# A change to a kernel

A Trainium2 kernel in Tile. Each change is traced through the code before it is run; then its result is given, and at the end why.

## The inputs

From the reference program:

~~~python
D_MODEL = 1024
BATCH = 1
SEQ = 256
DEPTH = 2
CHUNK = 128
RET_HEADS = 4
RET_DK = 128
RET_DV = 256
RET_QK_W = RET_HEADS * RET_DK
RET_V_W = RET_HEADS * RET_DV
DN_HEADS = 8
DN_DK = 128
DN_DV = 128
DN_QK_W = DN_HEADS * DN_DK
DN_V_W = DN_HEADS * DN_DV
CONV_K = 5
D_FF = 4 * D_MODEL
N_BRANCH = 2
ROPE_THETA = 10000.0
EPS = 1e-6
COL_SIZES = (RET_QK_W, RET_QK_W, RET_V_W, RET_V_W,
             DN_QK_W, DN_QK_W, DN_V_W, DN_V_W,
             2 * DN_HEADS, 2 * DN_HEADS, N_BRANCH * D_MODEL)
IN_COLS = 2 * RET_QK_W + 2 * RET_V_W + 2 * DN_QK_W + 2 * DN_V_W + 4 * DN_HEADS + N_BRANCH * D_MODEL
kernel_name = 'hybrid_retention_gated_deltanet_encoder'
_drawn_inputs = setup_inputs
def setup_inputs(seed: int = 0) -> dict:
    key = jax.random.key(seed)
    ks = jax.random.split(key, 16)
    f32 = jnp.float32
    def dense(k, shape, fan_in):
        return jax.random.normal(k, shape, f32) * fan_in ** -0.5
    def gain(k, shape):
        return 1.0 + 0.02 * jax.random.normal(k, shape, f32)
    x = jax.random.normal(ks[0], (BATCH, SEQ, D_MODEL), f32)
    norm1_g = gain(ks[1], (DEPTH, D_MODEL))
    w_in = dense(ks[2], (DEPTH, D_MODEL, IN_COLS), D_MODEL)
    conv_w = dense(ks[3], (DEPTH, CONV_K, 2 * DN_QK_W + DN_V_W), CONV_K)
    a_log = jnp.log(jax.random.uniform(ks[4], (DEPTH, 2, DN_HEADS), f32, 1.0, 16.0))
    dt = jnp.exp(jax.random.uniform(ks[5], (DEPTH, 2, DN_HEADS), f32, math.log(1e-3), math.log(1e-1)))
    dt_bias = dt + jnp.log(-jnp.expm1(-dt))
    ret_gn_g = gain(ks[6], (DEPTH, RET_V_W))
    dn_norm_g = gain(ks[7], (DEPTH, DN_DV))
    w_proj_ret = dense(ks[8], (DEPTH, RET_V_W, D_MODEL), RET_V_W)
    w_proj_dn = dense(ks[9], (DEPTH, DN_V_W, D_MODEL), DN_V_W)
    w_out = dense(ks[10], (DEPTH, D_MODEL, D_MODEL), D_MODEL)
    norm2_g = gain(ks[11], (DEPTH, D_MODEL))
    w_ff1 = dense(ks[12], (DEPTH, D_MODEL, D_FF), D_MODEL)
    w_ff2 = dense(ks[13], (DEPTH, D_FF, D_MODEL), D_FF)
    final_g = gain(ks[14], (D_MODEL,))
    return {'x': x, 'norm1_g': norm1_g, 'w_in': w_in, 'conv_w': conv_w, 'a_log': a_log,
            'dt_bias': dt_bias, 'ret_gn_g': ret_gn_g, 'dn_norm_g': dn_norm_g,
            'w_proj_ret': w_proj_ret, 'w_proj_dn': w_proj_dn, 'w_out': w_out,
            'norm2_g': norm2_g, 'w_ff1': w_ff1, 'w_ff2': w_ff2, 'final_g': final_g}
def setup_inputs(seed=0):
    import zlib
    import numpy as np
    out = dict(_drawn_inputs(seed))
    spreads = {}
    factors = {'ret_gn_g': 6.597, 'dn_norm_g': 6.834, 'final_g': 2.858}
    for name, (base, spread) in spreads.items():
        noise = np.random.default_rng([zlib.crc32(name.encode()), seed]).standard_normal(out[name].shape)
        drawn = base * np.exp(spread * noise) if base else spread * noise
        out[name] = jnp.asarray(drawn.astype(out[name].dtype))
    for name, factor in factors.items():
        out[name] = (out[name] * factor).astype(out[name].dtype)
    return out
~~~

## The kernel

This version passes the check below. Parts that the changes do not touch are left out, as marked.

~~~python
import math
from contextlib import ExitStack
import concourse.bass as bass
import concourse.tile as tile
from concourse import mybir
from concourse._compat import with_exitstack
F32 = mybir.dt.float32
F32R = mybir.dt.float32r
AF = mybir.ActivationFunctionType
ALU = mybir.AluOpType
AX = mybir.AxisListType
P = 128
D = 1024
S = 256
DEPTH = 2
NT = S // P
KT = D // P
DFF = 4096
RH, RDV = 4, 256
DH = 8
HH = 4
CK = 5
EPS = 1e-6
O_RQ, O_RK, O_RV, O_RG = 0, 512, 1024, 2048
# ... lines 25 to 35 stand in the diff
        return c.enter_context(tc.tile_pool(name=name, bufs=bufs, **kw))
    cst = pool("cst", 1)
    wp = pool("wp", 3)
    hp = pool("hp", 1)
# ... lines 40 to 46 stand in the diff
        nc.sync.dma_start(xh[j], x[:, 512 * j:512 * (j + 1)].rearrange("(t p) c -> p t c", p=P))
        if j == 0:
            nc.scalar.dma_start(cc[:, :C_COS], consts[:, :C_COS])
    ident = cc[:, C_ID:C_ID + P]
# ... lines 51 to 65 stand in the diff
    nega = cst.tile([P, DEPTH * 16], F32, tag="nega", name="nega")
    nc.scalar.dma_start(dtb, dt_bias.rearrange("l d h -> (l d h)").partition_broadcast(P))
    nc.scalar.dma_start(nega, a_log.rearrange("l d h -> (l d h)").partition_broadcast(P))
    nc.scalar.dma_start(cc[:, C_COS:], consts[:, C_COS:])
# ... lines 70 to 77 left out
    ps = aux.tile([P, 512], F32, tag="aux", name="ps_g")
    T.transpose(ps[:, :50], rows, ident[:50, :50])
    V.tensor_copy(gT, ps[:, :50])
    cw = []
    for l in range(DEPTH):
        t = cst.tile([P, CK * 24], F32, tag=f"cw{l}", name=f"cw{l}")
        ps = aux.tile([P, 512], F32, tag="aux", name="ps_cw")
# ... lines 85 to 90 stand in the diff
        G.tensor_tensor(o, i, mh[:, :n], ALU.pow)
    def rms(nm):
# ... lines 93 to 99 stand in the diff
        V.tensor_scalar(r, r, 1.0 / D, EPS, ALU.mult, ALU.add)
        powm(r, r, NT)
        return r
    def tsplit(src, scale, dst_hi, dst_lo, nm):
        for j in range(2):
            for q in range(2):
                ps = aux.tile([P, 2, S], F32, tag="aux", name="pst" + nm)
# ... lines 107 to 110 left out
                for i in range(2):
                    k = 4 * j + 2 * q + i
                    s = scale(k)
                    hi, lo = dst_hi[j][:, 2 * q + i, :], dst_lo[j][:, 2 * q + i, :]
                    A.activation(hi, ps[:, i, :], AF.Copy, scale=s)
                    V.scalar_tensor_tensor(lo, ps[:, i, :], s, hi.bitcast(F32), ALU.mult, ALU.subtract)
    def split(raw, n, shape_to):
        hi = wp.tile([P, 1024], F32R, tag="whi", name="whi")
        lo = wp.tile([P, 1024], F32R, tag="wlo", name="wlo")
        hv, lv = shape_to(hi), shape_to(lo)
# ... lines 121 to 168 stand in the diff
    hT_hi, hT_lo = None, None
    for l in range(DEPTH):
        mctx = ctx.enter_context(ExitStack())
        mx = pool(f"mx{l}", 1, None, mctx)
        dl = pool(f"dl{l}", 1, None, mctx)
        D64 = dl.tile([P, 8, 64], F32, tag="D64", name="D64")
        G.memset(D64, 0.0)
        hT_hi, hT_lo = halves("hTh", hp, "hTh"), halves("hTl", hp, "hTl")
        tsplit(xh, lambda k: gT[:, l * 8 + k:l * 8 + k + 1], hT_hi, hT_lo, "n1")
        r1 = rms("1")
        rh1 = sm.tile([P, NT], F32, tag="rh1", name="rh1")
        V.tensor_scalar(rh1, r1, 0.5, None, ALU.mult)
        ps = aux.tile([P, 512], F32, tag="aux", name="ps_rb")
        for t in range(NT):
            T.matmul(ps[:, t * P:(t + 1) * P], lhsT=r1[:, t:t + 1].broadcast_to([P, P]), rhs=ident,
                     start=True, stop=True)
        rbc = sm.tile([P, S], F32, tag="rbc", name="rbc", bufs=1)
        A.activation(rbc, ps[:, :S], AF.Copy)
        wl_ = w_in[l]
# ... lines 188 to 194 stand in the diff
            for k in range(KT):
                a, b = hT_hi[k // 4][:, k % 4, :], hT_lo[k // 4][:, k % 4, :]
                T.matmul(ps, lhsT=wh[:, k, :], rhs=a, start=k == 0, stop=False)
                T.matmul(ps, lhsT=wh[:, k, :], rhs=b, start=False, stop=False)
                T.matmul(ps, lhsT=wlo[:, k, :], rhs=a, start=False, stop=k == KT - 1)
            abT = sm.tile([32, S], F32, tag="abT", name="abT", bufs=1)
            A.activation(abT, ps[:32, :], AF.Copy)
# ... lines 202 to 212 stand in the diff
            V.reciprocal(beta, beta)
            ad = s16("ad")
            V.tensor_tensor(ad, ab[:, :, 16:32],
                            dtb[:, 16 * l:16 * l + 16].unsqueeze(1).broadcast_to([P, NT, 16]), ALU.add)
# ... lines 217 to 236 left out
            pg = aux.tile([P, 512], F32, tag="aux", name="ps_gc")
# ... lines 238 to 240 left out
            gc = s16("gc")
            for d in range(2):
                V.tensor_copy(gc[:, :, 8 * d:8 * d + 8], pv[:, d, :, 8 * d:8 * d + 8])
            egc, etot, nege = s16("egc"), s16("etot"), s16("nege")
            A.activation(egc, gc, AF.Exp)
            V.tensor_scalar(nege, egc, -1.0, None, ALU.mult)
            V.tensor_tensor(etot, pv[:, 2], gc, ALU.subtract)
            A.activation(etot, etot, AF.Exp)
# ... lines 249 to 286 stand in the diff
                        for c in range(NT):
                            T.transpose(pt[:, e, c, :], kq[i][:, e, kind, c * P:(c + 1) * P], ident)
                    if kind == 0:
                        for c in range(NT):
                            A.activation(ktok[:, c, 2 * i:2 * i + 2, :], pt[:, :, c, :], AF.Copy)
                    sq = sm.tile([P, 4, P], F32, tag="junk", name="sq")
                    A.activation(sq, pt.rearrange("p e c j -> p (e c) j"), AF.Square)
# ... lines 294 to 299 left out
            irk = sm.tile([P, NT, HH], F32, tag="irk", name="irk")
            V.tensor_tensor(irk, ssq[:, 0], rk, ALU.mult)
            rq = sm.tile([P, NT, HH], F32, tag="rq", name="rq")
            V.tensor_scalar(rq, rs[:, 1], 1.0 / math.sqrt(P), None, ALU.mult)
            sA = sm.tile([P, 2, NT, HH], F32, tag="sA", name="sA")
            for d in range(2):
# ... lines 306 to 312 stand in the diff
                for e in range(2):
                    vc = aa[e]
                    A.activation(vc, vc, AF.Silu)
                    for c in range(NT):
                        T.transpose(pt[:, e, c, :], vc[:, c * P:(c + 1) * P], ident)
# ... lines 318 to 339 stand in the diff
                sg = 1 if d == 0 else -1
                G.affine_select(ev, ev, pattern=[[0, 8], [sg, P]], base=0, channel_multiplier=-sg,
                                compare_op=ALU.is_ge, fill=0.0)
# ... lines 343 to 349 stand in the diff
                        for e in range(2):
                            h = 2 * i + e
                            V.scalar_tensor_tensor(Am[d][:, c, h, :], ps[:, e, 0, :], sA[:, d, c, h:h + 1],
# ... lines 353 to 416 stand in the diff
                             start=True, stop=True)
                for f in range(2):
# ... lines 419 to 483 stand in the diff
            V.tensor_tensor(sso, sso, q["rq"], ALU.mult)
            V.tensor_tensor(sso, sso, q["rq"], ALU.mult)
            V.tensor_scalar(sso, sso, 1.0 / P, EPS, ALU.mult, ALU.add)
            powm(f.rearrange("p c h -> p (c h)"), sso.rearrange("p c h -> p (c h)"), 8)
            V.tensor_tensor(f, f, q["rq"], ALU.mult)
            odt[hf], odf[hf] = od, f
# ... lines 490 to 495 stand in the diff
                t_ = mx.tile([P, RH, S], F32, tag=f"ra{kind}", name=f"rT{kind}")
                for t in range(NT):
# ... lines 498 to 509 stand in the diff
                        for t in range(NT):
                            T.transpose(pt[:, e, t * P:(t + 1) * P],
                                        u[:, t, (2 * i + e) * P:(2 * i + e + 1) * P], ident)
                    A.activation(t_[:, 2 * i:2 * i + 2, :], pt, AF.Copy)
                qk.append(t_)
# ... lines 515 to 520 stand in the diff
                    A.activation(t_[:, t, :], ps[t], AF.Copy, scale=r1[:, t:t + 1])
# ... lines 522 to 527 stand in the diff
                    A.activation(g_[:, t, :], ps[t], AF.Silu, scale=r1[:, t:t + 1])
                sT = mx.tile([P, 2, NT, S], F32, tag="tB", name="sT")
                for e in range(2):
                    h = 2 * j + e
                    ps = aux.tile([P, NT, S], F32, tag="aux", name="ps_st")
                    for m in range(NT):
                        T.matmul(ps[:, m], lhsT=kT[:, h, m * P:(m + 1) * P], rhs=qT[:, h, :], start=True, stop=True)
                    for m in range(NT):
                        V.tensor_tensor(sT[:, e, m, :], ps[:, m], gam[:, h, P - m * P:P - m * P + S], ALU.mult)
                for t in range(NT):
                    ps = aux.tile([P, 2, RDV], F32, tag="aux", name="ps_ro")
# ... lines 539 to 549 left out
                    V.tensor_scalar(rr, mv[:, :, 1], EPS, None, ALU.add)
                    powm(rr, rr, 2)
                    V.scalar_tensor_tensor(nb, mv[:, :, 0], -1.0, rr, ALU.mult, ALU.mult)
                    on = sm.tile([P, 2, RDV], F32, tag="junk", name="on")
                    for e in range(2):
                        A.activation(on[:, e, :], ps[:, e], AF.Identity, scale=rr[:, e:e + 1], bias=nb[:, e:e + 1])
                    gv = g_[:, t, :].rearrange("p (e d) -> p e d", e=2)
# ... lines 557 to 568 stand in the diff
            return hi, lo
        yTh, yTl = ra_pair("yr")
        tsplit(yr, lambda k: gT[:, 32 + 8 * l + k:33 + 8 * l + k], yTh, yTl, "yr")
        mA = [mx.tile([P, NT, 512], F32, tag=f"sg{j}", name=f"mA{j}") for j in range(2)]
        for j in range(2):
            ps = tok_chunk(wl_[:, O_GA + 512 * j:O_GA + 512 * (j + 1)], hT_hi, hT_lo, KT, "ga")
            for t in range(NT):
                A.activation(mA[j][:, t, :], ps[t], AF.Tanh, scale=rh1[:, t:t + 1])
# ... lines 577 to 585 stand in the diff
                    V.scalar_tensor_tensor(odt[j][:, t, h, :], odt[j][:, t, h, :], odf[j][:, t, h:h + 1],
                                           z_[:, t, h * P:(h + 1) * P], ALU.mult, ALU.mult)
        yTh, yTl = ra_pair("yd")
# ... lines 589 to 602 stand in the diff
            ps = tok_chunk(w_out[l][:, 512 * j:512 * (j + 1)], mTh, mTl, KT, "wo")
            for t in range(NT):
                V.tensor_tensor(xh[j][:, t, :], ps[t], xh[j][:, t, :], ALU.add)
        mctx.close()
        fctx = ctx.enter_context(ExitStack())
        ff = pool(f"ff{l}", 1, None, fctx)
        hT_hi, hT_lo = halves("hTh", hp, "h2h"), halves("hTl", hp, "h2l")
        tsplit(xh, lambda k: gT[:, 16 + l * 8 + k:17 + l * 8 + k], hT_hi, hT_lo, "n2")
        r2 = rms("2")
        rr2 = sm.tile([P, NT], F32, tag="rr2", name="rr2")
        V.tensor_tensor(rr2, r2, r2, ALU.mult)
# ... lines 614 to 620 stand in the diff
                z2 = ff.tile([P, S], F32, tag="fz2", name="fz2", bufs=3)
                A.activation(z, ps[e], AF.Relu)
                G.tensor_tensor(z2, z, z, ALU.mult)
                hi = fh[k // 4][:, k % 4, :]
                A.activation(hi, z2, AF.Copy)
                V.tensor_tensor(fl[k // 4][:, k % 4, :], z2, hi.bitcast(F32), ALU.subtract)
# ... lines 627 to 641 left out
def _consts():
    import numpy as np
    f = np.float32
    c = np.zeros((P, C_END), f)
    p = np.arange(P)
    c[:, C_ID:C_ID + P] = np.eye(P, dtype=f)
    c[:, C_TF:C_TF + P] = p[:, None] <= p[None, :]
    c[:, C_TB:C_TB + P] = p[:, None] >= p[None, :]
    c[:, C_ONE:C_ONE + P] = 1.0
    inv = (f(10000.0) ** (-np.arange(64, dtype=f) / f(64))).astype(f)
# ... lines 652 to 659 stand in the diff
        c[:, C_GAM + 384 * h:C_GAM + 384 * (h + 1)] = \
            np.exp(lg * np.abs(s[None, :] - P - p[:, None])) / math.sqrt(P)
    return c
_INS = ['x', 'norm1_g', 'w_in', 'conv_w', 'a_log', 'dt_bias', 'ret_gn_g', 'dn_norm_g',
        'w_proj_ret', 'w_proj_dn', 'w_out', 'norm2_g', 'w_ff1', 'w_ff2', 'final_g']
def kernel(**inputs):
# ... lines 666 to 672 left out
    for name in _INS:
        a = _np.ascontiguousarray(inputs[name])
        if name == 'x':
            a = a.reshape(S, D)
        arrays[f"in_{name}_dram"] = a
        args.append(nc.dram_tensor(f"in_{name}_dram", a.shape, _mybir.dt.from_np(a.dtype), kind="ExternalInput").ap())
# ... lines 679 to 685 stand in the diff
~~~

## The check

Each version is built for the chip and then run in the instruction-level simulator with its race detector on. The run must end, and the outputs must be finite and agree with the reference within bounds. A version can fail by a data race, a semaphore race, a deadlock, NaN or inf, wrong values, a read of memory that it has not written, or a refusal by the build. The simulator fills memory that was never written with NaN and refuses most reads of bytes that still belong to an earlier tile. Tile gives a tile its slot at its first write; tiles of one tag take their slots in the order in which the code first writes them, while other ready work may be reordered; a deadlock over slots is found when the kernel is built.

## Change 1, to the kernel above

~~~diff
--- before.py
+++ after.py
@@ -25,11 +25,13 @@
 O_DQ, O_DK, O_DV, O_DZ = 3072, 4096, 5120, 6144
 O_DB = 7168
 O_GA, O_GB = 7200, 8224
-C_ID, C_TF, C_TB, C_ONE, C_COS, C_SIN, C_GAM, C_END = 0, 128, 256, 384, 512, 768, 1024, 2560
+C_ID, C_TF, C_TB, C_ONE, C_COS, C_SIN, C_GAM, C_END = 0, 128, 256, 384, 512, 640, 768, 2304
 @with_exitstack
 def tile_trunk(ctx, tc, x, norm1_g, w_in, conv_w, a_log, dt_bias, ret_gn_g, dn_norm_g,
                w_proj_ret, w_proj_dn, w_out, norm2_g, w_ff1, w_ff2, final_g, consts, out):
     nc = tc.nc
+    DQ = nc.sync
+    CV = 4
     V, A, G, T = nc.vector, nc.scalar, nc.gpsimd, nc.tensor
     def pool(name, bufs, space=None, c=ctx):
         kw = {} if space is None else {"space": space}
@@ -40,7 +42,8 @@
     sm = pool("sm", 2)
     dr = pool("dr", 2, bass.MemoryType.DRAM)
     acc = pool("acc", 4, bass.MemoryType.PSUM)
-    aux = pool("aux", 4, bass.MemoryType.PSUM)
+    aux = pool("aux", 2, bass.MemoryType.PSUM)
+    dps = pool("dps", 2, bass.MemoryType.PSUM)
     xh = [hp.tile([P, NT, 512], F32, tag=f"x{j}", name=f"x{j}") for j in range(2)]
     cc = cst.tile([P, C_END], F32, tag="cc", name="cc")
     for j in range(2):
@@ -51,15 +54,17 @@
     trif = cc[:, C_TF:C_TF + P]
     trib = cc[:, C_TB:C_TB + P]
     ones = cc[:, C_ONE:C_ONE + P]
-    cosT = cc[:, C_COS:C_COS + 256].rearrange("p (t d) -> p t d", t=NT)
-    sinT = cc[:, C_SIN:C_SIN + 256].rearrange("p (t d) -> p t d", t=NT)
+    cosT = cc[:, C_COS:C_COS + 128].rearrange("p (t d) -> p t d", t=NT)
+    sinT = cc[:, C_SIN:C_SIN + 128].rearrange("p (t d) -> p t d", t=NT)
     gam = cc[:, C_GAM:C_END].rearrange("p (h s) -> p h s", h=RH)
-    rows = sm.tile([50, P], F32, tag="rows", name="rows", bufs=1)
+    ictx = ctx.enter_context(ExitStack())
+    ini = pool("ini", 1, None, ictx)
+    rows = ini.tile([50, P], F32, tag="rows", name="rows")
     for a, n, src in ((0, 16, norm1_g), (16, 16, norm2_g), (32, 16, ret_gn_g), (48, 2, dn_norm_g)):
         nc.scalar.dma_start(rows[a:a + n, :], src.rearrange("l (c p) -> (l c) p", p=P))
     crow = []
     for l in range(DEPTH):
-        c = sm.tile([CK * 24, P], F32, tag="crow", name=f"crow{l}", bufs=1)
+        c = ini.tile([CK * 24, P], F32, tag=f"crow{l}", name=f"crow{l}")
         nc.scalar.dma_start(c, conv_w[l].rearrange("k (c p) -> (k c) p", p=P))
         crow.append(c)
     dtb = cst.tile([P, DEPTH * 16], F32, tag="dtb", name="dtb")
@@ -85,6 +90,7 @@
         T.transpose(ps[:, :CK * 24], crow[l], ident[:CK * 24, :CK * 24])
         V.tensor_copy(t, ps[:, :CK * 24])
         cw.append(t)
+    ictx.close()
     A.activation(nega, nega, AF.Exp)
     V.tensor_scalar(nega, nega, -1.0, None, ALU.mult)
     def powm(o, i, n):
@@ -93,7 +99,7 @@
         ss = sm.tile([P, 2, NT], F32, tag="ss", name="ss" + nm)
         for j in range(2):
             for t in range(NT):
-                junk = sm.tile([P, 512], F32, tag="junk", name="junk" + nm)
+                junk = sm.tile([P, 512], mybir.dt.bfloat16, tag="jb", name="junk" + nm, bufs=1)
                 A.activation(junk, xh[j][:, t, :], AF.Square, accum_out=ss[:, j, t:t + 1])
         r = sm.tile([P, NT], F32, tag="r" + nm[:1], name="r" + nm)
         V.tensor_tensor(r, ss[:, 0, :], ss[:, 1, :], ALU.add)
@@ -121,48 +127,39 @@
         A.activation(hv, raw, AF.Copy)
         V.tensor_tensor(lv, raw, hv.bitcast(F32), ALU.subtract)
         return hv, lv
-    WPRI = 400
+    WPRI = 100
+    WRAW = 4
     def tok_chunk(w, hi, lo, nk, nm):
         ps = [acc.tile([P, 512], F32, tag="acc", name=f"pa{nm}{t}") for t in range(NT)]
-        for u in range(nk // 4):
+        for u in range(nk // 2):
             with tc.high_priority(offset=WPRI):
-                raw = wp.tile([P, 4, 512], F32, tag="wraw", name="wraw")
+                raw = wp.tile([P, 2, 512], F32, tag="wraw", name="wraw", bufs=WRAW)
+                nc.sync.dma_start(raw, w[256 * u:256 * (u + 1), :].rearrange("(k p) c -> p k c", p=P))
+                wh, wl = split(raw, 1024, lambda z: z.rearrange("p (k c) -> p k c", k=2))
+            for kk in range(2):
+                k = 2 * u + kk
+                for t in range(NT):
+                    a = hi[k // 4][:, k % 4, t * P:(t + 1) * P]
+                    b = lo[k // 4][:, k % 4, t * P:(t + 1) * P]
+                    T.matmul(ps[t], lhsT=a, rhs=wh[:, kk, :], start=k == 0, stop=False)
+                    T.matmul(ps[t], lhsT=a, rhs=wl[:, kk, :], start=False, stop=False)
+                    T.matmul(ps[t], lhsT=b, rhs=wh[:, kk, :], start=False, stop=k == nk - 1)
+        return ps
+    def chan_pair(w, hi, lo, nm):
+        ps = [acc.tile([P, 512], F32, tag="acc", name=f"pc{nm}{i}")[:, :S] for i in range(2)]
+        for u in range(2):
+            with tc.high_priority(offset=WPRI):
+                raw = wp.tile([P, 4, 256], F32, tag="wraw", name="wrawc", bufs=WRAW)
                 nc.sync.dma_start(raw, w[512 * u:512 * (u + 1), :].rearrange("(k p) c -> p k c", p=P))
-                pieces = [split(raw[:, 2 * i:2 * i + 2, :], 1024,
-                                lambda z: z.rearrange("p (k c) -> p k c", k=2)) for i in range(2)]
+                wh, wl = split(raw, 1024, lambda z: z.rearrange("p (k c) -> p k c", k=4))
             for i in range(2):
-                wh, wl = pieces[i]
-                for kk in range(2):
-                    k = 4 * u + 2 * i + kk
-                    for t in range(NT):
-                        a = hi[k // 4][:, k % 4, t * P:(t + 1) * P]
-                        b = lo[k // 4][:, k % 4, t * P:(t + 1) * P]
-                        T.matmul(ps[t], lhsT=a, rhs=wh[:, kk, :], start=k == 0, stop=False)
-                        T.matmul(ps[t], lhsT=a, rhs=wl[:, kk, :], start=False, stop=False)
-                        T.matmul(ps[t], lhsT=b, rhs=wh[:, kk, :], start=False, stop=k == nk - 1)
-        return ps
-    def chan_pair(w, hi, lo, nm, both=False):
-        with tc.high_priority(offset=WPRI):
-            raw = wp.tile([P, KT, 256], F32, tag="wraw", name="wrawc")
-            nc.sync.dma_start(raw, w.rearrange("(k p) c -> p k c", p=P))
-            pieces = [split(raw[:, :, P * i:P * (i + 1)], 1024,
-                            lambda z: z.rearrange("p (k c) -> p k c", k=KT)) for i in range(2)]
-        ps = [acc.tile([P, 512], F32, tag="acc", name=f"pc{nm}{i}")[:, :S] for i in range(2)]
-        def mm(i, k):
-            wh, wl = pieces[i]
-            a, b = hi[k // 4][:, k % 4, :], lo[k // 4][:, k % 4, :]
-            T.matmul(ps[i], lhsT=wh[:, k, :], rhs=a, start=k == 0, stop=False)
-            T.matmul(ps[i], lhsT=wh[:, k, :], rhs=b, start=False, stop=False)
-            T.matmul(ps[i], lhsT=wl[:, k, :], rhs=a, start=False, stop=k == KT - 1)
-        if both:
-            for half in range(2):
-                for i in range(2):
-                    for k in range(4 * half, 4 * half + 4):
-                        mm(i, k)
-        else:
-            for i in range(2):
-                for k in range(KT):
-                    mm(i, k)
+                for kk in range(4):
+                    k = 4 * u + kk
+                    a, b = hi[u][:, kk, :], lo[u][:, kk, :]
+                    c = slice(P * i, P * (i + 1))
+                    T.matmul(ps[i], lhsT=wh[:, kk, c], rhs=a, start=k == 0, stop=False)
+                    T.matmul(ps[i], lhsT=wh[:, kk, c], rhs=b, start=False, stop=False)
+                    T.matmul(ps[i], lhsT=wl[:, kk, c], rhs=a, start=False, stop=k == KT - 1)
         return ps
     def halves(tag, p, nm, dt=F32R):
         return [p.tile([P, 4, S], dt, tag=f"{tag}{j}", name=f"{nm}{j}") for j in range(2)]
@@ -188,7 +185,7 @@
         sc = {}
         def gates_small():
             with tc.high_priority(offset=WPRI):
-                raw = wp.tile([P, KT, P], F32, tag="wraw", name="wrawab")
+                raw = wp.tile([P, KT, P], F32, tag="wraw", name="wrawab", bufs=WRAW)
                 nc.sync.dma_start(raw, wl_[:, O_DB:O_DB + P].rearrange("(k p) c -> p k c", p=P))
                 wh, wlo = split(raw, 1024, lambda z: z.rearrange("p (k c) -> p k c", k=KT))
             ps = acc.tile([P, 512], F32, tag="acc", name="ps_ab")[:, :S]
@@ -202,11 +199,11 @@
             pt = aux.tile([P, 512], F32, tag="aux", name="ps_abt")
             for t in range(NT):
                 T.transpose(pt[:, 32 * t:32 * t + 32], abT[:, t * P:(t + 1) * P], ident[:32, :32])
-            ab = sm.tile([P, NT, 32], F32, tag="ab", name="ab")
+            ab = sm.tile([P, NT, 32], F32, tag="ab", name="ab", bufs=1)
             for t in range(NT):
                 V.tensor_scalar(ab[:, t, :], pt[:, 32 * t:32 * t + 32], r1[:, t:t + 1], None, ALU.mult)
             def s16(nm):
-                return sm.tile([P, NT, 16], F32, tag=nm, name=nm)
+                return sm.tile([P, NT, 16], F32, tag=nm, name=nm, bufs=1)
             beta = s16("beta")
             A.activation(beta, ab[:, :, 0:16], AF.Exp, scale=-1.0)
             V.tensor_scalar(beta, beta, 1.0, None, ALU.add)
@@ -249,38 +246,42 @@
             pr = aux.tile([P, 512], F32, tag="aux", name="ps_gr")
             for d, tri in enumerate((trif, trib)):
                 T.matmul(pr[:32, P * d:P * (d + 1)], lhsT=g2, rhs=tri, start=True, stop=True)
-            gr = sm.tile([32, 2, P], F32, tag="gr", name="gr", bufs=1)
+            gr = sm.tile([32, 2, P], F32, tag="abT", name="gr", bufs=1)
             A.activation(gr.rearrange("p d i -> p (d i)"), pr[:32, :256], AF.Copy)
             rowd = dr.tile([2, NT, 2, DH, P], F32, tag="rowd", name="rowd")
-            nc.sync.dma_start(rowd.rearrange("x t d h i -> (t d h) x i"), gr)
+            DQ.dma_start(rowd.rearrange("x t d h i -> (t d h) x i"), gr)
             sc.update(beta=beta, gc=gc, egc=egc, etot=etot, nege=nege, rowd=rowd)
         cstate = {"n": 0}
-        def conv_pair(off, cwoff, both=False):
-            ps = chan_pair(wl_[:, off:off + 256], hT_hi, hT_lo, "d", both)
+        def conv_pair(off, cwoff):
+            ps = chan_pair(wl_[:, off:off + 256], hT_hi, hT_lo, "d")
             res = []
             for i in range(2):
                 xp = xpads[cstate["n"] % 3]
                 cstate["n"] += 1
                 V.tensor_tensor(xp[:, 2:2 + S], ps[i], rbc, ALU.mult)
                 ct = cwoff + i
+                def wk(k):
+                    return cw[l][:, k * 24 + ct:k * 24 + ct + 1]
                 a = sm.tile([P, S], F32, tag="cacc", name="cacc", bufs=3)
-                A.activation(a, xp[:, 0:S], AF.Copy, scale=cw[l][:, ct:ct + 1])
-                for k in range(1, CK):
-                    V.scalar_tensor_tensor(a, xp[:, k:k + S], cw[l][:, k * 24 + ct:k * 24 + ct + 1], a,
-                                           ALU.mult, ALU.add)
+                b = sm.tile([P, S], F32, tag="cac2", name="cac2", bufs=2)
+                A.activation(a, xp[:, 0:S], AF.Copy, scale=wk(0))
+                A.activation(b, xp[:, 4:4 + S], AF.Copy, scale=wk(4))
+                for k in (1, 2, 3):
+                    V.scalar_tensor_tensor(a, xp[:, k:k + S], wk(k), a, ALU.mult, ALU.add)
+                G.tensor_tensor(a, a, b, ALU.add)
                 res.append(a)
             return res
         odt = [None, None]
         odf = [None, None]
         def half_inputs(hf):
-            kq = [dl.tile([P, 2, 2, S], F32, tag=f"kq{i}", name=f"kq{i}") for i in range(2)]
-            ktok = dl.tile([P, NT, HH, P], F32, tag="ktok", name="ktok")
-            vtok = dl.tile([P, NT, HH, P], F32, tag="vtok", name="vtok")
+            kq = [dl.tile([P, 2, 2, S], F32, tag=f"kq{i}", name=f"kq{i}", bufs=2) for i in range(2)]
+            ktok = dl.tile([P, NT, HH, P], F32, tag="ktok", name="ktok", bufs=2)
             ssq = sm.tile([P, 2, NT, HH], F32, tag="ssq", name="ssq")
             for kind, (off, co) in enumerate(((O_DK, 8), (O_DQ, 0))):
                 for i in range(2):
+                    yield
                     h0 = HH * hf + 2 * i
-                    aa = conv_pair(off + P * h0, co + h0, both=(hf == 0 and kind == 0 and i == 0))
+                    aa = conv_pair(off + P * h0, co + h0)
                     pt = aux.tile([P, 2, NT, P], F32, tag="aux", name="ps_kt")
                     for e in range(2):
                         A.activation(kq[i][:, e, kind, :], aa[e], AF.Silu)
@@ -306,7 +307,12 @@
                 hs = slice(8 * d + HH * hf, 8 * d + HH * hf + HH)
                 V.tensor_tensor(sA[:, d], rk, sc["beta"][:, :, hs], ALU.mult)
                 V.tensor_tensor(sA[:, d], sA[:, d], rk, ALU.mult)
+            return dict(kq=kq, ktok=ktok, irk=irk, rq=rq, sA=sA)
+        def half_v(hf, q):
+            irk = q["irk"]
+            vtok = dl.tile([P, NT, HH, P], F32, tag="vtok", name="vtok", bufs=2)
             for i in range(2):
+                yield
                 h0 = HH * hf + 2 * i
                 aa = conv_pair(O_DV + P * h0, 16 + h0)
                 pt = aux.tile([P, 2, NT, P], F32, tag="aux", name="ps_vt")
@@ -318,22 +324,24 @@
                 for c in range(NT):
                     V.tensor_tensor(vtok[:, c, 2 * i:2 * i + 2, :], pt[:, :, c, :],
                                     irk[:, c, 2 * i:2 * i + 2].unsqueeze(2).broadcast_to([P, 2, P]), ALU.mult)
-            return dict(kq=kq, ktok=ktok, vtok=vtok, rq=rq, sA=sA)
-        def delta(hf, q):
-            kq, ktok, vtok = q["kq"], q["ktok"], q["vtok"]
-            sA = q["sA"]
-            def hcol(t, d, c, h):
-                i = 8 * d + HH * hf + h
-                return t[:, c, i:i + 1]
-            E = [dl.tile([P, NT, HH, P], F32, tag=f"E{d}", name=f"E{d}") for d in range(2)]
+            q["vtok"] = vtok
+        def hcol(t, hf, d, c, h):
+            i = 8 * d + HH * hf + h
+            return t[:, c, i:i + 1]
+        def delta_a(hf, q):
+            kq, sA = q["kq"], q["sA"]
+            if hf == 0:
+                E = [dl.tile([P, NT, HH, P], F32, tag=f"E{d}", name=f"E{d}") for d in range(2)]
+            else:
+                E = [mx.tile([P, NT, HH, P], F32, tag=t, name="E" + t) for t in ("tB", "od1")]
             Am = [dl.tile([P, NT, HH, P], F32, tag=f"A{d}", name=f"A{d}") for d in range(2)]
             for d in range(2):
                 for c in range(NT):
-                    nc.sync.dma_start(
+                    DQ.dma_start(
                         E[d][:, c], sc["rowd"][d, c, d, HH * hf:HH * hf + HH, :].partition_broadcast(P))
                 for c in range(NT):
                     for h in range(HH):
-                        V.tensor_scalar(E[d][:, c, h, :], E[d][:, c, h, :], hcol(sc["gc"], d, c, h), 0.0,
+                        V.tensor_scalar(E[d][:, c, h, :], E[d][:, c, h, :], hcol(sc["gc"], hf, d, c, h), 0.0,
                                         ALU.subtract, ALU.min)
                 A.activation(E[d], E[d], AF.Exp)
                 ev = E[d].rearrange("p c h i -> p (c h) i")
@@ -343,7 +351,7 @@
             for c in range(NT):
                 cs = slice(c * P, (c + 1) * P)
                 for i in range(2):
-                    ps = aux.tile([P, 2, 2, P], F32, tag="aux", name="ps_kk")
+                    ps = dps.tile([P, 2, 2, P], F32, tag="dps", name="ps_kk")
                     for e in range(2):
                         T.matmul(ps[:, e], lhsT=kq[i][:, e, 0, cs], rhs=kq[i][:, e, :, cs], start=True, stop=True)
                     for d in range(2):
@@ -353,64 +361,68 @@
                                                    E[d][:, c, h, :], ALU.mult, ALU.mult)
                         V.tensor_tensor(E[d][:, c, 2 * i:2 * i + 2, :], ps[:, :, 1, :],
                                         E[d][:, c, 2 * i:2 * i + 2, :], ALU.mult)
-            adg = dl.tile([P, 16, 32], F32, tag="tmp", name="adg", bufs=4)
+            adg = sm.tile([P, 16, 32], F32, tag="junk", name="adg")
             Av = [a.rearrange("p c h i -> p (c h) i") for a in Am]
             for b in range(4):
                 bs = slice(32 * b, 32 * b + 32)
                 V.tensor_copy(adg[bs, 0:8, :], Av[0][bs, :, bs])
                 V.transpose(adg[bs, 8:16, :], Av[1][bs, :, bs])
             gd = dr.tile([64, 1024], F32, tag="gd", name="gd")
-            nc.sync.dma_start(gd.rearrange("(u b) (j i) -> (b j) u i", b=4, i=32), adg)
+            DQ.dma_start(gd.rearrange("(u b) (j i) -> (b j) u i", b=4, i=32), adg)
             Gm = dl.tile([64, 32, 32], F32, tag="G", name="Gm")
-            nc.sync.dma_start(Gm, gd.rearrange("q (j i) -> q j i", i=32))
+            DQ.dma_start(Gm, gd.rearrange("q (j i) -> q j i", i=32))
             X = dl.tile([64, 32, 32], F32, tag="X", name="X")
-            V.tensor_scalar(X, Gm, -1.0, None, ALU.mult)
-            V.memset(X.rearrange("p a b -> p (a b)")[:, 0:1024:33], 1.0)
-            for j in range(1, 31):
-                n = 31 - j
-                tm = sm.tile([64, 16, 16], F32, tag="stm", name="stm")
-                tv = tm.rearrange("p a b -> p (a b)")[:, :j * n].rearrange("p (a b) -> p a b", a=j)
-                V.tensor_tensor(tv, Gm[:, j, j + 1:].unsqueeze(1).broadcast_to([64, j, n]),
-                                X[:, 0:j, j:j + 1].broadcast_to([64, j, n]), ALU.mult)
-                V.tensor_tensor(X[:, 0:j, j + 1:], X[:, 0:j, j + 1:], tv, ALU.subtract)
+            for e, c0, c1 in ((V, 0, CV), (G, CV, 32)):
+                V.tensor_scalar(X[:, c0:c1, :], Gm[:, c0:c1, :], -1.0, None, ALU.mult)
+                V.memset(X.rearrange("p a b -> p (a b)")[:, 33 * c0:33 * c1 - 32:33], 1.0)
+                for j in range(c0 + 1, 31):
+                    n, w = 31 - j, min(j, c1) - c0
+                    tm = sm.tile([64, 256], F32, tag=f"stm{c0}", name="stm", bufs=1)
+                    tv = tm[:, :w * n].rearrange("p (a b) -> p a b", a=w)
+                    e.tensor_tensor(tv, Gm[:, j, j + 1:].unsqueeze(1).broadcast_to([64, w, n]),
+                                    X[:, c0:c0 + w, j:j + 1].broadcast_to([64, w, n]), ALU.mult)
+                    e.tensor_tensor(X[:, c0:c0 + w, j + 1:], X[:, c0:c0 + w, j + 1:], tv, ALU.subtract)
             XT = dl.tile([64, 32, 32], F32, tag="G", name="XT")
             V.tensor_copy(XT, X.rearrange("p a b -> p b a"))
             xd, xtd = (dr.tile([64, 1024], F32, tag=t, name=t) for t in ("xd", "xtd"))
-            nc.sync.dma_start(xd.rearrange("q (a b) -> q a b", a=32), X)
-            nc.sync.dma_start(xtd.rearrange("q (a b) -> q a b", a=32), XT)
+            DQ.dma_start(xd.rearrange("q (a b) -> q a b", a=32), X)
+            DQ.dma_start(xtd.rearrange("q (a b) -> q a b", a=32), XT)
             xv, xtv = (t.rearrange("(d u b) (a e) -> d b a u e", d=2, b=4, e=32) for t in (xd, xtd))
             Dv = (xtv, xv)
             DTv = (xv, xtv)
             PB = ((0, 2), (1, 3))
             QB = ((1, 3), (0, 2))
-            Dsel = dl.tile([P, 2, 8, 64], F32, tag="tmp", name="Dsel", bufs=4)
+            Dsel = dl.tile([P, 2, 8, 64], F32, tag="tmp", name="Dsel", bufs=2)
             DTt = [dl.tile([P, 8, P], F32, tag=f"DT{d}", name=f"DT{d}") for d in range(2)]
             G.memset(Dsel, 0.0)
             for d in range(2):
                 G.memset(DTt[d], 0.0)
                 for e in range(2):
                     pb = PB[d][e]
-                    nc.sync.dma_start(Dsel[32 * pb:32 * pb + 32, d, :, 32 * e:32 * e + 32], Dv[d][d, pb])
+                    DQ.dma_start(Dsel[32 * pb:32 * pb + 32, d, :, 32 * e:32 * e + 32], Dv[d][d, pb])
                     b = 2 * d + e
-                    nc.sync.dma_start(D64[32 * b:32 * b + 32, :, 32 * e:32 * e + 32], Dv[d][d, b])
+                    DQ.dma_start(D64[32 * b:32 * b + 32, :, 32 * e:32 * e + 32], Dv[d][d, b])
                 for b in range(4):
-                    nc.sync.dma_start(DTt[d][32 * b:32 * b + 32, :, 32 * b:32 * b + 32], DTv[d][d, b])
-            Yt = dl.tile([P, 2, 8, 64], F32, tag="tmp", name="Yt", bufs=4)
-            for d in range(2):
-                e = d
-                q0, qe = 32 * QB[d][0], 32 * QB[d][e]
-                ps = aux.tile([P, 8, 64], F32, tag="aux", name="ps_y")
+                    DQ.dma_start(DTt[d][32 * b:32 * b + 32, :, 32 * b:32 * b + 32], DTv[d][d, b])
+            Yt = dl.tile([P, 2, 8, 64], F32, tag="tmp", name="Yt", bufs=2)
+            for d in range(2):
+                ps = dps.tile([P, 8, 64], F32, tag="dps", name="ps_y")
                 for u in range(8):
                     T.matmul(ps[:, u, :], lhsT=Av[d][:, u, :], rhs=Dsel[:, d, u, :], start=True, stop=True)
                 A.activation(Yt[:, d], ps, AF.Copy)
-                pm = aux.tile([P, 512], F32, tag="aux", name="ps_m")
+            for d in range(2):
+                e = d
+                qe = 32 * QB[d][e]
+                pm = dps.tile([P, 512], F32, tag="dps", name="ps_m")
                 for u in range(8):
                     T.matmul(pm[:32, 32 * u:32 * u + 32], lhsT=DTt[d][:, u, qe:qe + 32],
                              rhs=Yt[:, d, u, 32 * e:32 * e + 32], start=True, stop=True)
                 pc = PB[d][e] % 2
                 V.tensor_scalar(D64[qe:qe + 32, :, 32 * pc:32 * pc + 32],
                                 pm[:32, :256].rearrange("p (u c) -> p u c", u=8), -1.0, None, ALU.mult)
-                ps = aux.tile([P, 8, 64], F32, tag="aux", name="ps_mt")
+            for d in range(2):
+                q0 = 32 * QB[d][0]
+                ps = dps.tile([P, 8, 64], F32, tag="dps", name="ps_mt")
                 for u in range(8):
                     T.matmul(ps[:64, u, :], lhsT=Yt[:, d, u, :],
                              rhs=DTt[d][:, u, :].rearrange("p (a b) -> p a b", a=2)[:, :, q0:q0 + 32],
@@ -419,65 +431,78 @@
                     pb, qb = PB[d][f], QB[d][f]
                     V.tensor_scalar(DTt[d][32 * pb:32 * pb + 32, :, 32 * qb:32 * qb + 32],
                                     ps[32 * f:32 * f + 32, :, 32 * f:32 * f + 32], -1.0, None, ALU.mult)
-            Y6 = dl.tile([P, 8, 64], F32, tag="tmp", name="Y6", bufs=4)
-            for d in range(2):
-                s0, o0 = (0, 64) if d == 0 else (64, 0)
-                ss, oo = slice(s0, s0 + 64), slice(o0, o0 + 64)
-                ps = aux.tile([P, 8, 64], F32, tag="aux", name="ps_y6")
+            Y6 = dl.tile([P, 8, 64], F32, tag="tmp", name="Y6", bufs=2)
+            half = (slice(0, 64), slice(64, 128))
+            for d in range(2):
+                ss, oo = half[d], half[1 - d]
+                ps = dps.tile([P, 8, 64], F32, tag="dps", name="ps_y6")
                 for u in range(8):
                     T.matmul(ps[:64, u, :], lhsT=Av[d][ss, u, oo], rhs=D64[ss, u, :], start=True, stop=True)
                 A.activation(Y6[oo], ps[:64], AF.Copy)
-                ps = aux.tile([P, 8, 64], F32, tag="aux", name="ps_m6")
+            for d in range(2):
+                ss, oo = half[d], half[1 - d]
+                ps = dps.tile([P, 8, 64], F32, tag="dps", name="ps_m6")
                 for u in range(8):
                     T.matmul(ps[:64, u, :], lhsT=Y6[oo, u, :], rhs=DTt[d][oo, u, oo], start=True, stop=True)
                 V.tensor_scalar(DTt[d][ss, :, oo], ps[:64], -1.0, None, ALU.mult)
+            q.update(E=E, DT=DTt)
+        def delta_b(hf, q):
+            kq, ktok, vtok, sA, E, DTt = (q[n] for n in ("kq", "ktok", "vtok", "sA", "E", "DT"))
             dx = [dl.tile([P, 2, HH, P], F32, tag=t, name="dx" + t) for t in ("G", "X")]
-            St = dl.tile([P, 2, HH, P], F32, tag="tmp", name="St", bufs=4)
-            ds_ = dl.tile([P, 2, HH, P], F32, tag="tmp", name="ds", bufs=4)
+            St = dl.tile([P, 2, HH, P], F32, tag="tmp", name="St", bufs=2)
+            ds_ = dl.tile([P, 2, HH, P], F32, tag="tmp", name="ds", bufs=2)
             for d in range(2):
                 c = d
-                ps = aux.tile([P, HH, P], F32, tag="aux", name="ps_d1")
+                ps = dps.tile([P, HH, P], F32, tag="dps", name="ps_d1")
                 for h in range(HH):
                     T.matmul(ps[:, h], lhsT=DTt[d][:, c * HH + h, :], rhs=vtok[:, c, h, :], start=True, stop=True)
                 V.tensor_tensor(dx[0][:, d], ps, sA[:, d, c, :].unsqueeze(2).broadcast_to([P, HH, P]), ALU.mult)
-                V.tensor_tensor(ds_[:, d], dx[0][:, d], sc["etot"][:, c, 8 * d + HH * hf:8 * d + HH * hf + HH].unsqueeze(2).broadcast_to([P, HH, P]),
-                                ALU.mult)
-                ps = aux.tile([P, HH, P], F32, tag="aux", name="ps_s")
+                i0 = 8 * d + HH * hf
+                V.tensor_tensor(ds_[:, d], dx[0][:, d],
+                                sc["etot"][:, c, i0:i0 + HH].unsqueeze(2).broadcast_to([P, HH, P]), ALU.mult)
+            for d in range(2):
+                c = d
+                ps = dps.tile([P, HH, P], F32, tag="dps", name="ps_s")
                 for h in range(HH):
                     T.matmul(ps[:, h], lhsT=ktok[:, c, h, :], rhs=ds_[:, d, h, :], start=True, stop=True)
                 A.activation(St[:, d], ps, AF.Copy)
-            Rt = dl.tile([P, 2, HH, P], F32, tag="tmp", name="Rt", bufs=4)
+            Rt = dl.tile([P, 2, HH, P], F32, tag="tmp", name="Rt", bufs=2)
             for d in range(2):
                 c = 1 - d
                 cs = slice(c * P, (c + 1) * P)
-                ps = aux.tile([P, HH, P], F32, tag="aux", name="ps_ks")
+                ps = dps.tile([P, HH, P], F32, tag="dps", name="ps_ks")
                 for h in range(HH):
                     T.matmul(ps[:, h], lhsT=kq[h // 2][:, h % 2, 0, cs], rhs=St[:, d, h, :], start=True, stop=True)
                 for h in range(HH):
-                    V.scalar_tensor_tensor(Rt[:, d, h, :], ps[:, h], hcol(sc["nege"], d, c, h), vtok[:, c, h, :],
+                    V.scalar_tensor_tensor(Rt[:, d, h, :], ps[:, h], hcol(sc["nege"], hf, d, c, h), vtok[:, c, h, :],
                                            ALU.mult, ALU.add)
-                ps = aux.tile([P, HH, P], F32, tag="aux", name="ps_d2")
+            for d in range(2):
+                c = 1 - d
+                ps = dps.tile([P, HH, P], F32, tag="dps", name="ps_d2")
                 for h in range(HH):
                     T.matmul(ps[:, h], lhsT=DTt[d][:, c * HH + h, :], rhs=Rt[:, d, h, :], start=True, stop=True)
                 V.tensor_tensor(dx[1][:, d], ps, sA[:, d, c, :].unsqueeze(2).broadcast_to([P, HH, P]), ALU.mult)
-            od = mx.tile([P, NT, HH, P], F32, tag=f"od{hf}", name=f"od{hf}")
+            if hf == 0:
+                od = mx.tile([P, NT, HH, P], F32, tag="od0", name="od0")
+            else:
+                od = dl.tile([P, NT, HH, P], F32, tag="E0", name="od1")
             sso = sm.tile([P, NT, HH], F32, tag="sso", name="sso")
             for c in range(NT):
                 cs = slice(c * P, (c + 1) * P)
                 ds2 = 1 - c
-                o_sb = sm.tile([P, HH, P], F32, tag="junk", name="o_sb")
-                ps = aux.tile([P, HH, P], F32, tag="aux", name="ps_o")
+                o_sb = sm.tile([P, HH, P], F32, tag="djunk", bufs=1, name="o_sb")
+                ps = dps.tile([P, HH, P], F32, tag="dps", name="ps_o")
                 for h in range(HH):
                     T.matmul(ps[:, h], lhsT=E[ds2][:, c, h, :], rhs=dx[1][:, ds2, h, :], start=True, stop=False)
                     T.matmul(ps[:, h], lhsT=E[c][:, c, h, :], rhs=dx[0][:, c, h, :], start=False, stop=True)
                 A.activation(o_sb, ps, AF.Copy)
-                ps = aux.tile([P, HH, P], F32, tag="aux", name="ps_qs")
+                ps = dps.tile([P, HH, P], F32, tag="dps", name="ps_qs")
                 for h in range(HH):
                     T.matmul(ps[:, h], lhsT=kq[h // 2][:, h % 2, 1, cs], rhs=St[:, ds2, h, :], start=True, stop=True)
                 for h in range(HH):
-                    V.scalar_tensor_tensor(od[:, c, h, :], ps[:, h], hcol(sc["egc"], ds2, c, h), o_sb[:, h, :],
+                    V.scalar_tensor_tensor(od[:, c, h, :], ps[:, h], hcol(sc["egc"], hf, ds2, c, h), o_sb[:, h, :],
                                            ALU.mult, ALU.add)
-                sq = sm.tile([P, HH, P], F32, tag="junk", name="sqo")
+                sq = sm.tile([P, HH, P], F32, tag="djunk", bufs=1, name="sqo")
                 A.activation(sq, od[:, c], AF.Square)
                 V.tensor_reduce(sso[:, c, :], sq, AX.X, ALU.add)
             f = sm.tile([P, NT, HH], F32, tag=f"odf{hf}", name=f"odf{hf}")
@@ -490,6 +515,7 @@
         def retention():
             qk = []
             for kind, off in enumerate((O_RQ, O_RK)):
+                yield
                 ps = tok_chunk(wl_[:, off:off + 512], hT_hi, hT_lo, KT, "rq")
                 u = mx.tile([P, NT, 512], F32, tag="sg0", name="ru")
                 w_ = mx.tile([P, NT, 512], F32, tag="sg1", name="rw")
@@ -498,12 +524,12 @@
                     A.activation(u[:, t, :], ps[t], AF.Copy, scale=r1[:, t:t + 1])
                     uv = u[:, t, :].rearrange("p (h d) -> p h d", h=RH)
                     wv = w_[:, t, :].rearrange("p (h d) -> p h d", h=RH)
-                    for b in range(2):
-                        G.tensor_tensor(wv[:, :, 64 * b:64 * b + 64], uv[:, :, 64 - 64 * b:128 - 64 * b],
-                                        sinT[:, t, 64 * b:64 * b + 64].unsqueeze(1).broadcast_to([P, RH, 64]),
-                                        ALU.mult)
-                    G.tensor_tensor(uv, uv, cosT[:, t, :].unsqueeze(1).broadcast_to([P, RH, P]), ALU.mult)
-                    G.tensor_tensor(uv, uv, wv, ALU.add)
+                    cb, sb = (x_[:, t, :].unsqueeze(1).broadcast_to([P, 2 * RH, 64]) for x_ in (cosT, sinT))
+                    u8, w8 = (x_[:, t, :].rearrange("p (g d) -> p g d", d=64) for x_ in (u, w_))
+                    G.tensor_tensor(w8, u8, sb, ALU.mult)
+                    G.tensor_tensor(u8, u8, cb, ALU.mult)
+                    G.tensor_tensor(uv[:, :, :64], uv[:, :, :64], wv[:, :, 64:], ALU.subtract)
+                    G.tensor_tensor(uv[:, :, 64:], uv[:, :, 64:], wv[:, :, :64], ALU.add)
                 for i in range(2):
                     pt = aux.tile([P, 2, S], F32, tag="aux", name="ps_rt")
                     for e in range(2):
@@ -515,6 +541,7 @@
             qT, kT = qk
             v = []
             for j in range(2):
+                yield
                 ps = tok_chunk(wl_[:, O_RV + 512 * j:O_RV + 512 * (j + 1)], hT_hi, hT_lo, KT, "rv")
                 t_ = mx.tile([P, NT, 512], F32, tag=f"ra{2 + j}", name=f"rv{j}")
                 for t in range(NT):
@@ -522,6 +549,7 @@
                 v.append(t_)
             yr = []
             for j in range(2):
+                yield
                 ps = tok_chunk(wl_[:, O_RG + 512 * j:O_RG + 512 * (j + 1)], hT_hi, hT_lo, KT, "rg")
                 g_ = mx.tile([P, NT, 512], F32, tag=f"sg{j}", name=f"rg{j}")
                 for t in range(NT):
@@ -557,12 +585,25 @@
                     V.tensor_tensor(gv, gv, on, ALU.mult)
                 yr.append(g_)
             return yr
+        def drive(*gens):
+            res, live = [None] * len(gens), list(range(len(gens)))
+            while live:
+                for i in list(live):
+                    try:
+                        next(gens[i])
+                    except StopIteration as e:
+                        res[i] = e.value
+                        live.remove(i)
+            return res
         gates_small()
-        q0 = half_inputs(0)
-        delta(0, q0)
-        yr = retention()
-        q1 = half_inputs(1)
-        delta(1, q1)
+        q0, = drive(half_inputs(0))
+        delta_a(0, q0)
+        drive(half_v(0, q0))
+        delta_b(0, q0)
+        yr, q1 = drive(retention(), half_inputs(1))
+        delta_a(1, q1)
+        drive(half_v(1, q1))
+        delta_b(1, q1)
         def ra_pair(nm):
             hi = [mx.tile([P, 4, S], F32R, tag=f"ra{j}", name=f"{nm}h{j}") for j in range(2)]
             lo = [mx.tile([P, 4, S], F32R, tag=f"ra{2 + j}", name=f"{nm}l{j}") for j in range(2)]
@@ -577,9 +618,16 @@
             ps = tok_chunk(w_proj_ret[l][:, 512 * j:512 * (j + 1)], yTh, yTl, KT, "pr")
             for t in range(NT):
                 V.scalar_tensor_tensor(mA[j][:, t, :], mA[j][:, t, :], 1.0, ps[t], ALU.add, ALU.mult)
+        tB = []
+        for j in range(2):
+            ps = tok_chunk(wl_[:, O_GB + 512 * j:O_GB + 512 * (j + 1)], hT_hi, hT_lo, KT, "gb")
+            t_ = dl.tile([P, NT, 512], F32, tag=f"kq{j}", name=f"tB{j}", bufs=2)
+            for t in range(NT):
+                A.activation(t_[:, t, :], ps[t], AF.Tanh, scale=rh1[:, t:t + 1])
+            tB.append(t_)
         for j in range(2):
             ps = tok_chunk(wl_[:, O_DZ + 512 * j:O_DZ + 512 * (j + 1)], hT_hi, hT_lo, KT, "dz")
-            z_ = mx.tile([P, NT, 512], F32, tag="tB", name=f"z{j}")
+            z_ = dl.tile([P, NT, 512], F32, tag=("ktok", "vtok")[j], name=f"z{j}", bufs=2)
             for t in range(NT):
                 A.activation(z_[:, t, :], ps[t], AF.Silu, scale=r1[:, t:t + 1])
                 for h in range(HH):
@@ -589,14 +637,10 @@
         tsplit([o.rearrange("p t h i -> p t (h i)") for o in odt],
                lambda k: gT[:, 48 + l:49 + l], yTh, yTl, "yd")
         for j in range(2):
-            ps = tok_chunk(wl_[:, O_GB + 512 * j:O_GB + 512 * (j + 1)], hT_hi, hT_lo, KT, "gb")
-            tB = mx.tile([P, NT, 512], F32, tag="tB", name="tB")
-            for t in range(NT):
-                A.activation(tB[:, t, :], ps[t], AF.Tanh, scale=rh1[:, t:t + 1])
             ps = tok_chunk(w_proj_dn[l][:, 512 * j:512 * (j + 1)], yTh, yTl, KT, "pd")
             for t in range(NT):
-                V.scalar_tensor_tensor(tB[:, t, :], tB[:, t, :], 1.0, ps[t], ALU.add, ALU.mult)
-                G.tensor_tensor(mA[j][:, t, :], mA[j][:, t, :], tB[:, t, :], ALU.add)
+                V.scalar_tensor_tensor(tB[j][:, t, :], tB[j][:, t, :], 1.0, ps[t], ALU.add, ALU.mult)
+                G.tensor_tensor(mA[j][:, t, :], mA[j][:, t, :], tB[j][:, t, :], ALU.add)
         mTh, mTl = ra_pair("mt")
         tsplit(mA, lambda k: 0.5, mTh, mTl, "mt")
         for j in range(2):
@@ -614,7 +658,7 @@
         fh = [ff.tile([P, 4, S], F32R, tag=f"fh{i}", name=f"fh{i}") for i in range(8)]
         fl = [ff.tile([P, 4, S], F32R, tag=f"fl{i}", name=f"fl{i}") for i in range(8)]
         for i in range(16):
-            ps = chan_pair(w_ff1[l][:, 256 * i:256 * (i + 1)], hT_hi, hT_lo, "f1", both=(i == 0))
+            ps = chan_pair(w_ff1[l][:, 256 * i:256 * (i + 1)], hT_hi, hT_lo, "f1")
             for e in range(2):
                 k = 2 * i + e
                 z = ff.tile([P, S], F32, tag="fz", name="fz", bufs=3)
@@ -652,8 +696,8 @@
     for t in range(NT):
         ang = (f(1) * (p + P * t).astype(f)[:, None] * inv[None, :]).astype(f)
         co, si = np.cos(ang.astype(np.float64)), np.sin(ang.astype(np.float64))
-        c[:, C_COS + P * t:C_COS + P * (t + 1)] = np.concatenate([co, co], 1)
-        c[:, C_SIN + P * t:C_SIN + P * (t + 1)] = np.concatenate([-si, si], 1)
+        c[:, C_COS + 64 * t:C_COS + 64 * (t + 1)] = co
+        c[:, C_SIN + 64 * t:C_SIN + 64 * (t + 1)] = si
     s = np.arange(384)
     for h in range(RH):
         lg = math.log(1.0 - 2.0 ** (-5.0 - h))
@@ -679,7 +723,8 @@
     arrays["consts_dram"] = _consts()
     args.append(nc.dram_tensor("consts_dram", (P, C_END), F32, kind="ExternalInput").ap())
     args.append(nc.dram_tensor("out_0_dram", (S, D), F32, kind="ExternalOutput").ap())
-    with _tile.TileContext(nc) as tc:
+    with _tile.TileContext(nc, schedule_with_timeline_sim=True) as tc:
         tile_trunk(tc, *args)
     r = _run(nc, [arrays], core_ids=[0])
     return r.results[0]["out_0_dram"].reshape(1, S, D)
+_TC=dict(schedule_with_timeline_sim=True)
~~~

### Trace

1. The hunks, in order.
 - Constants: `C_COS..C_END` become 512, 640, 768, 2304; adds `DQ = nc.sync`, `CV = 4`.
 - PSUM: `aux` 4 to 2, new `dps` with 2.
 - Setup: views `cosT`, `sinT`; `rows` and `crow` move to pool `ini`, closed early.
 - `rms`: junk becomes bf16, tag `jb`, one slot.
 - Weights: `wraw` becomes 4 KiB x 4; `tok_chunk` and `chan_pair` are rewritten.
 - Gates: `ab` and `s16` get one slot; `gr` shares tag `abT`.
 - Conv: tap 4 goes to `b` (tag `cac2`), added by GpSimd.
 - Halves become generators; `kq`, `ktok`, `vtok` get two slots.
 - Delta: split into `delta_a` and `delta_b`; `tmp` 4 to 2; new homes for `E`, `adg`, `od1`; the `X` loop is split over two engines.
 - Retention: rotation rewritten, yields added; `drive` added.
 - Tail: `tB` and `z_` move into `dl` tags. `_consts` and the `TileContext` argument change.

2. Constants. `C_COS` to `C_SIN` is 128 columns, two blocks of 64, written by `c[:, C_COS + 64 * t:...] = co`. `gam` spans 768 to 2304 = 1536 = 4*384, which matches `C_GAM + 384 * h`. The two DMAs still cover `[:C_COS]` and `[C_COS:]`. Closed.

3. Rotation. Is the sign kept after the negative sine was dropped? Before: first half u0*cos - u1*sin, second u1*cos + u0*sin. Now `w8 = u8*sb` gives u0*sin and u1*sin; `u8` is scaled by cos; then `uv[:, :, :64]` minus `wv[:, :, 64:]`, and `uv[:, :, 64:]` plus `wv[:, :, :64]`. Equal. `u8` is [P,8,64], the broadcast is [P,2*RH,64] = [P,8,64]. All operands are in SBUF, legal for GpSimd.

4. PSUM. 4 + 2 + 2 = 8 banks, each tile [P,512] F32 = 2 KiB: exactly the 8 banks of the Trainium skill's "PSUM — Partial Sum Buffer". Does any code need three `aux` or `dps` tiles at once? In `delta_a` and `delta_b` every `ps` is drained before the next in its chain; `ps_o` is drained by `A.activation(o_sb, ps, AF.Copy)` before `ps_qs`. In the gates `pg` is alive while `pr` may start, making two. Lines 217 to 236 are left out and might touch `aux`; nothing printed needs three.

5. Weights. `tok_chunk`, nk = 8: u = 0 takes rows 0 to 255 (k = 0, 1), u = 3 rows 768 to 1023 (k = 6, 7), stop at k = 7. `chan_pair`: u = 0 gives k 0 to 3, u = 1 gives 4 to 7, with `hi[u][:, kk, :]` the same as `hi[k // 4][:, k % 4, :]`. `wh[:, kk, c]` is [P,128] stationary. The two interleaved accumulation groups sit in separate `acc` tiles, so separate banks; one group's start cannot clear the other's bits. One `whi`/`wlo` pair is needed at a time out of three slots. Closed.

6. Conv. `b` reads `xp[:, 4:4 + S]`, columns 4 to 259, the same columns the former k = 4 trip read. Taps 0, 1, 2, 3 go in `a`, tap 4 is added. `b` is dead after the add, so two `cac2` slots suffice; `cacc` holds two results with a third free.

7. The `X` split. Rows of X are independent: each update reads `X[row, j]` and `Gm[j]`. V: c0 = 0, c1 = 4. j = 1: w = 1, n = 30; j = 4: w = 4, n = 27, 108 elements; j = 30: w = 4, n = 1. GpSimd: c0 = 4, first j = 5: w = 1, n = 26; j = 17: w = 13, n = 14, 182 of 256; j = 30: w = 26, n = 1. Row r is first updated at j = r + 1 in both, as before. Diagonal: `0:100:33` gives 0, 33, 66, 99; `132:1024:33` ends at 1023. V owns floats 0 to 127, GpSimd 128 to 1023, so they cannot overlap. `Gm` is only read. Tags `stm0` and `stm4` are separate. GpSimd's consecutive instructions are no barrier between its cores, but each core reads only its own partitions here, and Tile adds the waits. Closed.

8. `tmp` with two slots, a deadlock candidate. First writes in code order: `Dsel`, `Yt`, `Y6`, then `ds_` (in the `ps_d1` loop), `St`, `Rt`.
 - `Dsel` slot 0, `Yt` slot 1.
 - `Y6` needs `Dsel` dead: its last read is `ps_y`, earlier.
 - `ds_` needs `Yt` dead: last read `ps_mt`, earlier.
 - `St` needs `Y6` dead: last read `ps_m6`, earlier.
 - `Rt` needs `ds_` dead: last read `ps_s`; splitting the d loop puts both trips before `Rt`.
 At half 1, `Dsel` follows the last reads of `St` and `Rt`. No cycle.

9. Reordered d loops. `pm` reads DTt column block `qe` before `ps_mt` writes off-diagonals, for each d, and the two d use distinct `DTt[d]`. `half[d]` gives ss = 0:64, oo = 64:128 for d = 0, reversed for d = 1, the former values. `Y6[oo]` halves are both written before either is read for its own d.

10. Borrowed tags. `E` at half 1 takes mx `tB` and `od1`. `tB` held `sT` (1024 floats), last read inside `retention`, which `drive` finishes before `delta_a(1, q1)`. `od1` has only this user. The new od of half 1 takes dl `E0`, whose half-0 tile was last read in `delta_b(0)`. Does od overwrite the E it is computed from? At half 1 the E live in mx, so no. `tB{j}` takes `kq{j}`, third tile of two slots: the half-0 slot, free after `delta_b(0)`. `z0` and `z1` take `ktok` and `vtok` alike. All are 4 KiB.

11. Shared small tags. `gr` is [32,2,P] = 1024 B, as is `abT` [32,S]; `abT` is read by the transposes to `pt`, long before `gr`. `djunk` with one slot: `o_sb` is read by the od update, then `sqo` is written and reduced, then the next c. `adg` fits `junk` (512 floats) and all 128 partitions are written over the four b. One-slot `s16` tiles carry distinct names in the printed lines.

12. Generators. Do tiles straddle a yield while the other generator needs the slot? At each yield `acc`, `aux`, `junk` and `cacc` tiles are used up; what stays is `kq`, `ktok`, `ssq`, and the mx tiles of retention, disjoint tags. `retention` yields six times, `half_inputs` four; `drive` removes each at its `StopIteration` and keeps its value. `q["vtok"]` is set before `delta_b`, `q["E"]` and `q["DT"]` by `delta_a`.

13. bf16 junk. Only the discarded elementwise output narrows; `accum_out=ss[...]` is F32, and the Trainium skill's "ScalarE activation tables" page says the accumulator adds fp32 results. A builder objection to the bf16 output cannot be read from the code.

14. Space, bytes per partition, by difference.
 - wp: `wraw` 24576 to 16384, -8192.
 - dl: kq +8192, ktok +4096, vtok +4096, tmp -8192, so +8192.
 - cst: -1024.
 - sm: rows -512, crow -512, gr -1024, jb +1024, djunk +2048, cac2 +2048, stm 0, ab -256, six seen `s16` tags -768: +2048.
 Net +1024 at most. The total: hp 24576, wp 40960, mx 36864, dl 75776 make 178176. sm comes to about 19 KiB and cst with pads about 14 KiB, near 207 KiB of the roughly 208 usable. Small tiles are partly left out, so the sum cannot be finished. `ini` is closed before mx and dl open, and does not add to the peak. This stays a real but unproven risk.

15. Weighing. No printed line yields a race, a cycle, an unwritten read or a wrong index. The riskiest new access is od of half 1 in tag `E0`, closed by `E = [mx.tile(...) for t in ("tB", "od1")]`; next is the two-slot `tmp`, closed by the loop splits. The leftover doubt is the tight SBUF total, then the builder's view of the bf16 junk. The forecast is a pass, with a build refusal the likeliest failure.

Verdict before the run: it passes the check (chance of passing: 80 in 100).

### Result

The version passed the check.

## Why change 1 passed

A near version deadlocked:

~~~text
DeadlockException: Deadlock detected!
Tile sT_2529 (needed by I-2533, InstTensorTensor from kernel.py::564) is waiting for a slot of tag 'tB' of pool 'mx0' (bufs=1); all of that tag's slots are held by EtB_2069.
Tile cacc_2869 (needed by I-2871, InstActivation from kernel.py::267) is waiting for a slot of tag 'cacc' (without tag= or offset=, a tile's tag is its name) of pool 'sm' (bufs=3); all of that tag's slots are held by cacc_2643, cacc_2652, cacc_2860.
Tile mA0_3041 (needed by I-3117, InstActivation from kernel.py::620) is waiting for a slot of tag 'sg0' of pool 'mx0' (bufs=1); all of that tag's slots are held by rg0_2526.
[cut]
~~~

From that version to this one:

~~~diff
--- before.py
+++ after.py
@@ -601,10 +601,7 @@
         drive(half_v(0, q0))
         delta_b(0, q0)
-        def second():
-            q1 = yield from half_inputs(1)
-            delta_a(1, q1)
-            yield from half_v(1, q1)
-            return q1
-        yr, q1 = drive(retention(), second())
+        yr, q1 = drive(retention(), half_inputs(1))
+        delta_a(1, q1)
+        drive(half_v(1, q1))
         delta_b(1, q1)
         def ra_pair(nm):
~~~

The easiest place to break was slot reuse of tag `tB` in `mx`, a one-slot tag. Retention writes `sT = mx.tile([P, 2, NT, S], F32, tag="tB", name="sT")`, and half 1 writes `E` through `for t in ("tB", "od1")`.

The passing order is `yr, q1 = drive(retention(), half_inputs(1))`, then `delta_a(1, q1)`. All `sT` tiles are written and read inside `retention`, so `EtB` comes after them, and its readers in `delta_b` need nothing from retention that is still waiting.

The near version put `delta_a(1, q1)` inside `second()`. `half_inputs` yields four times, so in round five it ends and `delta_a(1, q1)` runs, while `retention` has stopped at its fifth yield, before the first `sT`. `EtB` then takes `tB` first. The message says `sT_2529` waits while the slot is "held by EtB_2069". `EtB` is last read in `delta_b(1, q1)`, which needs `vtok` from `half_v(1, q1)`, written later; its tiles queue behind retention's (the blocked `cacc_2869` is likely one of them).

The rule, from the task's statement of Tile and from the message: first writes of one tag follow code order, and a slot stays held until its tile's last use.

On a chip. No chip run of this version is shown, and a pass in the simulator leaves that open.

The trace in hindsight. Step 10 decided it: `sT` is "last read inside `retention`, which `drive` finishes before `delta_a(1, q1)`". Step 12's yield counts, six and four, are right. Step 15 ranked `od` in `E0` above this place.

Step 7 is false in "V owns floats 0 to 127, GpSimd 128 to 1023, so they cannot overlap": the loop's `V.tensor_scalar` and `V.memset` also write floats 128 to 1023 on the Vector engine for `c0` = 4. Only the `e.tensor_tensor` updates are split that way; Tile orders the rest.

Step 8 is also false in "splitting the d loop puts both trips before `Rt`", and step 15 in "closed by the loop splits": the former single loop held both `ps_s` trips and already ended before the first write of `Rt`. The order of the lifetimes that step 8 lists is what lets `tmp` work with two slots.

The pass settles the doubts on SBUF space and the bf16 `jb` output. Steps 4 and 14 rested on left-out lines, and step 14's "about 19 KiB" and "about 14 KiB" were estimates.

To carry over. When two instruction streams are interleaved by generators, list every one-slot tag that both use and check, yield by yield, that the earlier tile's last use is emitted before the other stream first writes that tag.
